# A change to a kernel

A Trainium2 kernel in Tile. Each change is traced through the code before it is run; then its result is given, and at the end why.

## The inputs

From the reference program:

~~~python
D_MODEL = 1024
BATCH = 1
SEQ = 2048
DEPTH = 1
D_MIX = D_MODEL
S5_WIDTH = D_MIX // 4
S5_GROUP = 16
S5_GROUPS = S5_WIDTH // S5_GROUP
S5_STATE = 64
S5_MIN_DECAY = 1e-4
GLA_WIDTH = D_MIX // 2
GLA_HEADS = 4
GLA_DV = GLA_WIDTH // GLA_HEADS
GLA_DK = GLA_DV // 2
GLA_KEY_WIDTH = GLA_HEADS * GLA_DK
GLA_GATE_RANK = 16
GLA_TAU = 16.0
GLA_CHUNK = 64
LRU_WIDTH = D_MIX - S5_WIDTH - GLA_WIDTH
LRU_BLOCKS = 8
LRU_BLOCK = LRU_WIDTH // LRU_BLOCKS
LRU_CONV = 4
LRU_C = 8.0
D_FF = 4 * D_MODEL
DEEPNORM_ALPHA = (2 * DEPTH) ** 0.25
DEEPNORM_BETA = (8 * DEPTH) ** -0.25
LN_EPS = 1e-5
RMS_EPS = 1e-6
SPLIT_SIZES = (S5_WIDTH, GLA_KEY_WIDTH, GLA_KEY_WIDTH, GLA_WIDTH, GLA_WIDTH,
               GLA_GATE_RANK, LRU_WIDTH, LRU_WIDTH)
D_IN = sum(SPLIT_SIZES)
kernel_name = 'hymba_style_s5_gla_rglru_deepnorm'
_first_inputs = setup_inputs
_narrow_inputs = setup_inputs
~~~

The reference program's inputs, by name, type and shape:

~~~text
x: float32 [1, 2048, 1024]
ln_in_g: float32 [1024]
ln_in_b: float32 [1024]
w_in: float32 [1, 1024, 2320]
s5_lambda_re: float32 [1, 16, 64]
s5_lambda_im: float32 [1, 16, 64]
s5_log_dt: float32 [1, 16]
s5_b_re: float32 [1, 16, 64, 16]
s5_b_im: float32 [1, 16, 64, 16]
s5_c_re: float32 [1, 16, 16, 64]
s5_c_im: float32 [1, 16, 16, 64]
s5_d: float32 [1, 256]
s5_w_glu: float32 [1, 256, 256]
gla_w_gate_up: float32 [1, 16, 256]
gla_b_gate: float32 [1, 256]
gla_norm_g: float32 [1, 128]
lru_conv_w: float32 [1, 4, 256]
lru_conv_b: float32 [1, 256]
lru_w_r: float32 [1, 8, 32, 32]
lru_b_r: float32 [1, 256]
lru_w_i: float32 [1, 8, 32, 32]
lru_b_i: float32 [1, 256]
lru_lambda: float32 [1, 256]
w_out: float32 [1, 1024, 1024]
ln1_g: float32 [1, 1024]
ln1_b: float32 [1, 1024]
mlp_w1: float32 [1, 1024, 4096]
mlp_w2: float32 [1, 4096, 1024]
ln2_g: float32 [1, 1024]
ln2_b: float32 [1, 1024]
~~~

## The kernel

This version passes the check below. Parts that the changes do not touch are left out, as marked.

~~~python
import math
from contextlib import ExitStack
import concourse.bass as bass
import concourse.tile as tile
from concourse import mybir
from concourse.masks import make_identity
from concourse._compat import with_exitstack
F32 = mybir.dt.float32
F32R = mybir.dt.float32r
I32 = mybir.dt.int32
AF = mybir.ActivationFunctionType
ALU = mybir.AluOpType
P = 128
SEQ = 2048
D = 1024
KD = D // P
DFF = 4096
ALPHA = 2.0 ** 0.25
LN_EPS = 1e-5
RMS_EPS = 1e-6
TAU_INV = 1.0 / 16.0
BLK = 512
NBLK = SEQ // BLK
C_U, C_Q, C_K, C_V, C_R, C_GZ, C_LX, C_LG = 0, 256, 512, 768, 1280, 1792, 1808, 2064
NCH = SEQ // 8
# ... lines 26 to 33 left out
):
    nc = tc.nc
    V, S, G, T = nc.vector, nc.scalar, nc.gpsimd, nc.tensor
    PSUM = bass.MemoryType.PSUM
# ... lines 38 to 40 left out
    w1_v = mlp_w1[0].rearrange("(k p) f -> p k f", p=P)
    def load(dst, src):
        nc.sync.dma_start(dst, src)
    def store(dst, src):
        nc.sync.dma_start(dst, src)
    def gload(dst, src):
        nc.gpsimd.dma_start(dst, src)
    gstore = gload
    const = ctx.enter_context(tc.tile_pool(name="const", bufs=1))
    dram = ctx.enter_context(tc.tile_pool(name="dram", bufs=1, space=bass.MemoryType.DRAM))
    actp = ctx.enter_context(tc.tile_pool(name="actp", bufs=1))
    wp = ctx.enter_context(tc.tile_pool(name="wp", bufs=4))
    rowp = ctx.enter_context(tc.tile_pool(name="rowp", bufs=2))
    wst = ctx.enter_context(tc.tile_pool(name="wst", bufs=2))
    gbp = ctx.enter_context(tc.tile_pool(name="gbp", bufs=2))
    smallp = ctx.enter_context(tc.tile_pool(name="smallp", bufs=4))
    ps_mm = ctx.enter_context(tc.tile_pool(name="ps_mm", bufs=4, space=PSUM))
    ps_tp = ctx.enter_context(tc.tile_pool(name="ps_tp", bufs=2, space=PSUM))
    ps_sm = ctx.enter_context(tc.tile_pool(name="ps_sm", bufs=2, space=PSUM))
    h_d = dram.tile([SEQ, D], F32, name="h_d")
    h1_d = dram.tile([SEQ, D], F32, name="h1_d")
    mix_d = dram.tile([KD, P, SEQ], F32, name="mix_d")
    u_d = dram.tile([SEQ, 256], F32, name="u_d")
    y_d = dram.tile([SEQ, 256], F32, name="y_d")
    s5w_d = dram.tile([P, 16, 5, P], F32, name="s5w_d")
    tab_d = dram.tile([P, 16, 2, NCH + 1], F32, name="tab_d")
    ident = const.tile([P, P], F32, name="ident")
    make_identity(nc, ident)
    cst = const.tile([P, 8], F32, name="cst")
# ... lines 70 to 72 left out
    act = actp.tile([P, 2, KD, 2, BLK], F32R, name="act")
    def f(ap):
        return ap.bitcast(F32)
    def split(pair, src):
        S.activation(pair[:, 0], src, AF.Copy)
        V.tensor_tensor(pair[:, 1], src, f(pair[:, 0]), op=ALU.subtract)
    def ln_gb(g_ap, b_ap, nm):
        g_t = gbp.tile([P, D], F32, tag="gb", name=f"g_{nm}")
        b_t = gbp.tile([P, D], F32, tag="gb", name=f"b_{nm}")
        load(g_t, g_ap.partition_broadcast(P))
        load(b_t, b_ap.partition_broadcast(P))
        return g_t, b_t
    def ln_row(r, gb, nm):
        st = smallp.tile([P, 2, 6], F32, tag="lnst", name=f"st_{nm}")
        for c in range(2):
            V.bn_stats(st[:, c, :], r[:, c * 512:(c + 1) * 512])
        mv = smallp.tile([P, 2], F32, tag="lnmv", name=f"mv_{nm}")
        V.bn_aggr(mv, st)
        rs = smallp.tile([P, 2], F32, tag="lnrs", name=f"rs_{nm}")
        V.tensor_scalar(rs[:, 0:1], mv[:, 1:2], LN_EPS, None, op0=ALU.add)
        G.tensor_tensor(rs[:, 1:2], rs[:, 0:1], mhalf_c, op=ALU.pow)
        V.scalar_tensor_tensor(r, r, mv[:, 0:1], gb[0], op0=ALU.subtract, op1=ALU.mult)
        V.scalar_tensor_tensor(r, r, rs[:, 1:2], gb[1], op0=ALU.mult, op1=ALU.add)
    def rows_to_act(r, half, t, nm):
        for kh in range(2):
            tp = ps_tp.tile([P, 4, P], F32, tag="tp", name=f"tp_{nm}_{kh}")
            for j in range(4):
                k = 4 * kh + j
                T.transpose(tp[:, j, :], r[:, k * P:(k + 1) * P], ident)
            hi = act[:, half, 4 * kh:4 * kh + 4, 0, t * P:(t + 1) * P]
            lo = act[:, half, 4 * kh:4 * kh + 4, 1, t * P:(t + 1) * P]
            S.activation(hi, tp, AF.Copy)
            V.tensor_tensor(lo, tp, f(hi), op=ALU.subtract)
    def col2(ap, nm):
        t = const.tile([P, 2], F32, name=nm)
        load(t, ap.rearrange("(c p) -> p c", p=P))
        return t
    gb_in = ln_gb(ln_in_g, ln_in_b, "in")
    def ln_in_rows(b):
        res = []
        for t in range(4):
            tok = b * BLK + t * P
            r = rowp.tile([P, D], F32, tag="row", name=f"xr_{b}_{t}")
            load(r, xf[tok:tok + P, :])
            ln_row(r, gb_in, f"in{b}_{t}")
            store(h_d[tok:tok + P, :], r)
            res.append(r)
        return res
    def unit(shape, srcs, nm):
        st = wst.tile([P] + shape, F32, tag="wst", name=f"st_{nm}")
        for ix, src in srcs:
            load(st[ix], src)
        pr = wp.tile([P, 2] + shape, F32R, tag="w", name=f"w_{nm}")
        split(pr, st)
        return pr
    ALL = slice(None)
    def unit_in(c0, w, k0=0, nk=KD, nm="w", c1=None, w1n=0):
        srcs = [((ALL, ALL, slice(0, w)), w_in_v[:, k0:k0 + nk, c0:c0 + w])]
        if w1n:
            srcs.append(((ALL, ALL, slice(w, w + w1n)), w_in_v[:, k0:k0 + nk, c1:c1 + w1n]))
        return unit([nk, w + w1n], srcs, nm)
    def lru_params():
        pr = {}
        pr["cb"] = col2(lru_conv_b[0], "lcb")
        pr["br"] = col2(lru_b_r[0], "lbr")
        pr["bi"] = col2(lru_b_i[0], "lbi")
        cw = const.tile([P, 2, 4], F32, name="lcw")
        for ct in range(2):
            for j in range(4):
                gload(cw[:, ct, j:j + 1], lru_conv_w[0][j, ct * P:(ct + 1) * P].rearrange("(p o) -> p o", o=1))
        pr["cw"] = cw
        bd = const.tile([P, 2, 2, P], F32, name="lbd")
        V.memset(bd, 0.0)
        for wi, w in enumerate((lru_w_r, lru_w_i)):
            for blk in range(8):
                ct, q = divmod(blk, 4)
                gload(bd[32 * q:32 * q + 32, ct, wi, 32 * q:32 * q + 32], w[0][blk])
        pr["bd"] = bd
        lam = col2(lru_lambda[0], "llam")
        e = const.tile([P, 2], F32, name="lru_e")
        w_ = const.tile([P, 8], F32, name="lru_w")
        V.tensor_scalar(w_[:, 0:2], lam, -1.0, None, op0=ALU.mult)
        V.tensor_tensor(w_[:, 2:4], lam, w_[:, 0:2], op=ALU.min)
        exp_acc(e, w_[:, 2:4], const, "lru", (P, 2))
        V.tensor_scalar(w_[:, 4:6], e, 2.0, None, op0=ALU.add)
        V.reciprocal(w_[:, 4:6], w_[:, 4:6])
        V.tensor_tensor(w_[:, 4:6], w_[:, 4:6], e, op=ALU.mult)
        z = w_[:, 4:6]
        V.tensor_tensor(w_[:, 6:8], z, z, op=ALU.mult)
        z2 = w_[:, 6:8]
        q_ = const.tile([P, 2], F32, name="lru_q")
        cf = [2.0 / (2 * i + 1) for i in range(8)]
        V.tensor_scalar(q_, z2, cf[7], None, op0=ALU.mult)
        for i in range(6, 0, -1):
            V.scalar_tensor_tensor(q_, q_, cf[i], z2, op0=ALU.add, op1=ALU.mult)
        V.scalar_tensor_tensor(q_, q_, cf[0], z, op0=ALU.add, op1=ALU.mult)
        c4 = const.tile([P, 2], F32, name="lru_c4")
        V.tensor_scalar(w_[:, 0:2], w_[:, 0:2], 0.0, None, op0=ALU.max)
        V.tensor_tensor(c4, q_, w_[:, 0:2], op=ALU.add)
        V.tensor_scalar(c4, c4, 4.0, None, op0=ALU.mult)
        pr["c4"] = c4
        c8n = const.tile([P, 2], F32, name="lru_c8n")
        V.tensor_scalar(c8n, c4, -2.0, None, op0=ALU.mult)
        pr["c8n"] = c8n
        carry = const.tile([P, 2], F32, name="lru_carry")
        V.memset(carry, 0.0)
        pr["carry"] = carry
        return pr
    MAGIC = 12582912.0
    def exp_acc(dst, src, pool, nm, shape):
        a = [pool.tile(list(shape), F32, name=f"ea{i}_{nm}") for i in range(4)]
        ni = pool.tile(list(shape), I32, name=f"eai_{nm}")
        xc, n, r, p = a
        V.tensor_scalar(xc, src, -88.0, 88.3, op0=ALU.max, op1=ALU.min)
        V.tensor_scalar(n, xc, 1.0 / math.log(2.0), MAGIC, op0=ALU.mult, op1=ALU.add)
        V.tensor_scalar(n, n, MAGIC, None, op0=ALU.subtract)
        V.scalar_tensor_tensor(r, n, -0.693359375, xc, op0=ALU.mult, op1=ALU.add)
        V.scalar_tensor_tensor(r, n, 2.12194440e-4, r, op0=ALU.mult, op1=ALU.add)
        V.tensor_scalar(p, r, 1.0 / 5040.0, None, op0=ALU.mult)
        for c in (1.0 / 720.0, 1.0 / 120.0, 1.0 / 24.0, 1.0 / 6.0, 0.5, 1.0):
            V.scalar_tensor_tensor(p, p, c, r, op0=ALU.add, op1=ALU.mult)
        V.tensor_scalar(ni, n, 127.0, 8388608.0, op0=ALU.add, op1=ALU.mult)
        V.tensor_scalar(p, p, 1.0, None, op0=ALU.add)
        V.tensor_tensor(dst, p, ni.bitcast(F32), op=ALU.mult)
    def gla_params():
        pr = {}
        bg = const.tile([P, 2], F32, name="gbg")
        gload(bg, gla_b_gate[0].rearrange("(c p) -> p c", p=P))
        pr["bg"] = bg
        ng = const.tile([P, 1], F32, name="gng")
        gload(ng, gla_norm_g[0].rearrange("(p o) -> p o", o=1))
        pr["ng"] = ng
        wgu = const.tile([16, 256], F32, name="wgu")
        gload(wgu, gla_w_gate_up[0])
        pr["wgu"] = wgu
        cm = const.tile([P, 4, 64], F32, name="cmask")
        V.memset(cm, 1.0)
        V.memset(cm[:, :, 0:1], 0.0)
        pr["cm"] = cm
        mk = const.tile([P, 1, 1, 64], I32, name="mk")
        mf = const.tile([P, 64], F32, name="mf")
        V.memset(mf, 1.0)
        for q in range(2):
            G.affine_select(mf[64 * q:64 * q + 64, :], mf[64 * q:64 * q + 64, :], pattern=[[1, 64]],
                            compare_op=ALU.is_ge, fill=0.0, base=0, channel_multiplier=-1)
        V.tensor_copy(mk[:, 0, 0, :], mf)
        pr["mk"] = mk
        lz = const.tile([P, 4, 2, 64], F32, name="lz")
        scb = const.tile([P, 2, 2, P], F32, name="scb")
        kz = const.tile([P, 2, 2, P], F32, name="kz")
        G.memset(lz, 0.0)
        G.memset(scb, 0.0)
        G.memset(kz, 0.0)
        pr["lz"], pr["scb"], pr["kz"] = lz, scb, kz
        return pr
    s5 = {}
    s5["rho"] = const.tile([P, 16], F32, name="s5rho")
    s5["carry"] = const.tile([P, 16], F32, name="s5carry")
    s5["apr"] = const.tile([P, 16, 9], F32, name="s5apr")
    s5["api"] = const.tile([P, 16, 9], F32, name="s5api")
    s5["bb1"] = None
    def dup_load(dst, src_pg):
        gload(dst[0:64], src_pg)
        gload(dst[64:128], src_pg)
    def s5_setup1(pool):
        def t16(nm):
            return pool.tile([P, 16], F32, name=f"s5_{nm}")
        def TT(o_, a, b, op):
            V.tensor_tensor(o_, a, b, op=op)
        lr, li, dtb, dt = t16("lr"), t16("li"), t16("dtb"), t16("dt")
        dup_load(lr, s5_lambda_re[0].rearrange("g p -> p g"))
        dup_load(li, s5_lambda_im[0].rearrange("g p -> p g"))
        gload(dtb, s5_log_dt[0].partition_broadcast(P))
        exp_acc(dt, dtb, pool, "dt", (P, 16))
        V.tensor_scalar(lr, lr, -1e-4, None, op0=ALU.min)
        lrdt, th, mag = t16("lrdt"), t16("th"), t16("mag")
# ... lines 249 to 267 left out
        ni = pool.tile([P, 16], I32, name="s5_ni")
        b0 = pool.tile([P, 16], I32, name="s5_b0")
        b1 = pool.tile([P, 16], I32, name="s5_b1")
# ... lines 271 to 324 left out
        b_1 = pool.tile([P, 16, 16], F32, name="s5_b1t")
        b_2 = pool.tile([P, 16, 16], F32, name="s5_b2t")
        tb = pool.tile([P, 16, 16], F32, name="s5_tb")
        br_v = s5_b_re[0].rearrange("g p c -> p g c")
        bi_v = s5_b_im[0].rearrange("g p c -> p g c")
        gload(b_1[0:64], br_v)
        gload(b_1[64:128], bi_v)
        gload(b_2[0:64], bi_v)
        gload(b_2[64:128], br_v)
        frb = fr.unsqueeze(2).to_broadcast([P, 16, 16])
        fib = fi.unsqueeze(2).to_broadcast([P, 16, 16])
        bb1, bb2 = s5["bb1"], s5["bb2"]
# ... lines 337 to 343 left out
        c1p, c2p = s5["c1p"], s5["c2p"]
        for hf in range(2):
            for o_, (a, b) in ((c1p, (s5_c_re, s5_c_im)), (c2p, (s5_c_im, s5_c_re))):
                ct_ = pool.tile([P, P], F32, tag="s5_cst", name="s5_cst")
                gload(ct_[:, 0:64], a[0][8 * hf:8 * hf + 8].rearrange("g c p -> (g c) p"))
                gload(ct_[:, 64:128], b[0][8 * hf:8 * hf + 8].rearrange("g c p -> (g c) p"))
                tp = ps_tp.tile([P, P], F32, tag="tp", name="s5_ctp")
# ... lines 351 to 354 left out
        lb = pool.tile([P, 16, 2, 17], F32, name="s5_lb")
        la = pool.tile([P, 16, 2, 17], F32, name="s5_la")
        wp_ = pool.tile([P, 16, 2, 8], F32, name="s5_wp")
        wq_ = pool.tile([P, 16, 2, 8], F32, name="s5_wq")
        def square(oc, os, ic, is_):
            TT(t1, ic, ic, ALU.mult)
            TT(t2, is_, is_, ALU.mult)
            TT(z, ic, is_, ALU.mult)
            TT(oc, t1, t2, ALU.subtract)
            V.tensor_scalar(os, z, 2.0, None, op0=ALU.mult)
        for _ in range(3):
# ... lines 366 to 385 left out
        for g in range(16):
            tb4 = pool.tile([P, 2, NCH + 1], F32, tag="s5_tab", name="s5_tab")
            p_ = pool.tile([P, 16, 16], F32, tag="s5_p", name="s5_p")
            q_ = pool.tile([P, 16, 16], F32, tag="s5_q", name="s5_q")
# ... lines 390 to 402 left out
            V.tensor_copy(tb4[:, 0, NCH:NCH + 1], la[:, g, 0, 16:17])
            V.tensor_scalar(tb4[:, 1, NCH:NCH + 1], la[:, g, 1, 16:17], -1.0, None, op0=ALU.mult)
            gstore(tab_d[:, g], tb4)
            if g % 2 == 1:
                yield
    def s5_setup2(pool):
        def TT(o_, a, b, op):
            V.tensor_tensor(o_, a, b, op=op)
        bb1, bb2, c1p, c2p = s5["bb1"], s5["bb2"], s5["c1p"], s5["c2p"]
        apr, api = s5["apr"], s5["api"]
        dsk = pool.tile([16, 16], F32, name="s5_dsk")
        gload(dsk, s5_d[0].rearrange("(g c) -> c g", c=16))
        aps = pool.tile([P, 16, 9], F32, name="s5_aps")
        V.tensor_copy(aps, api)
        V.tensor_scalar(aps[0:64], aps[0:64], -1.0, None, op0=ALU.mult)
        for bt in range(8):
            gs = slice(2 * bt, 2 * bt + 2)
            w5 = pool.tile([P, 2, 5, P], F32, tag="s5_w5", name="s5_w5", bufs=1)
            xa = pool.tile([P, 2, 8, 16], F32, tag="s5_xa", name="s5_xa")
            xb = pool.tile([P, 2, 9, 16], F32, tag="s5_xb", name="s5_xb")
            o1 = pool.tile([P, 2, 9, 16], F32, tag="s5_o1", name="s5_o1")
# ... lines 424 to 433 left out
            xr = pool.tile([P, 2, 8, 16], F32, tag="s5_xr", name="s5_xr")
            for d in range(8):
                V.tensor_copy(xr[:, :, 7 - d, :], xa[:, :, d, :])
            tp = ps_tp.tile([P, 2, P], F32, tag="tp", name="s5_xtp")
# ... lines 438 to 457 left out
            tps = ps_sm.tile([16, 2, P], F32, tag="sm", name="s5_tps")
# ... lines 459 to 462 left out
            tf = pool.tile([16, 2, P], F32, tag="s5_tf", name="s5_tf")
# ... lines 464 to 469 left out
            for i in range(8):
                gload(w5[16 * i:16 * i + 16, :, 2, 16 * i:P], tf[:, :, 0:P - 16 * i])
            gstore(s5w_d[:, gs], w5)
            yield
    gla = {}
    lru = {}
    def lru_unit(b, ct, xl, lg):
        pr = lru["p"]
        for s in range(2):
            o = 256 * s
            nm = f"{b}_{ct}_{s}"
            xc = lru["pool"].tile([P, 256], F32, tag="l_xc", name=f"xc_{nm}")
            V.tensor_scalar(xc, xl[:, o + 3:o + 259], pr["cw"][:, ct, 3:4], pr["cb"][:, ct:ct + 1],
                            op0=ALU.mult, op1=ALU.add)
            for j in range(3):
                V.scalar_tensor_tensor(xc, xl[:, o + j:o + j + 256], pr["cw"][:, ct, j:j + 1], xc,
                                       op0=ALU.mult, op1=ALU.add)
            ps = ps_sm.tile([P, 2, 256], F32, tag="sm", name=f"lps_{nm}")
            for wi in range(2):
                T.matmul(ps[:, wi, :], pr["bd"][:, ct, wi, :], xc, start=True, stop=True)
            rt = lru["pool"].tile([P, 256], F32, tag="l_r", name=f"lr_{nm}")
            gi = lru["pool"].tile([P, 256], F32, tag="l_gi", name=f"lgi_{nm}")
            pt = lru["pool"].tile([P, 256], F32, tag="l_p", name=f"lp_{nm}")
            S.activation(rt, ps[:, 0, :], AF.Sigmoid, bias=pr["br"][:, ct:ct + 1])
            S.activation(gi, ps[:, 1, :], AF.Sigmoid, bias=pr["bi"][:, ct:ct + 1])
            S.activation(pt, rt, AF.Exp, scale=pr["c8n"][:, ct:ct + 1])
            S.activation(rt, rt, AF.Tanh, scale=pr["c4"][:, ct:ct + 1])
            V.tensor_tensor(xc, xc, gi, op=ALU.mult)
            S.activation(gi, rt, AF.Sqrt)
            V.scalar_tensor_tensor(rt, pt, 1.0, rt, op0=ALU.add, op1=ALU.mult)
            V.scalar_tensor_tensor(xc, pt, 1.0, xc, op0=ALU.add, op1=ALU.mult)
            V.tensor_scalar(rt, rt, -1.0, 1.0, op0=ALU.mult, op1=ALU.add)
            V.tensor_tensor(xc, xc, gi, op=ALU.mult)
            V.tensor_tensor_scan(gi, rt, xc, pr["carry"][:, ct:ct + 1], op0=ALU.mult, op1=ALU.add)
            V.tensor_copy(pr["carry"][:, ct:ct + 1], gi[:, 255:256])
            V.tensor_tensor(gi, gi, lg[:, o:o + 256], op=ALU.mult)
            tok = b * BLK + o
            gstore(mix_d[6 + ct][:, tok:tok + 256], gi)
    def gla_unit(b, hp, s, q, k, v, gzT, sr, st):
# ... lines 509 to 511 left out
        nm = f"{b}_{hp}_{s}"
        pg = ps_sm.tile([P, 256], F32, tag="sm", name=f"pg_{nm}")
        T.matmul(pg, pr["wgu"][:, hp * P:hp * P + P], gzT[0:16, o:o + 256], start=True, stop=True)
        a_ = pool.tile([P, 256], F32, tag="g_a", name=f"ga_{nm}")
        b_ = pool.tile([P, 256], F32, tag="g_b", name=f"gb_{nm}")
        c_ = pool.tile([P, 256], F32, tag="g_c", name=f"gc_{nm}")
        d_ = pool.tile([P, 256], F32, tag="g_d", name=f"gd_{nm}")
        bg = pr["bg"][:, hp:hp + 1]
        S.activation(c_, pg, AF.Abs, bias=bg)
        V.tensor_scalar(b_, pg, bg, 0.0, op0=ALU.add, op1=ALU.min)
# ... lines 522 to 524 left out
        V.tensor_tensor_scan(a_, pr["cm"].rearrange("p c i -> p (c i)"), b_, 0.0, op0=ALU.mult, op1=ALU.add)
# ... lines 526 to 531 left out
        dec = smallp.tile([P, 4], F32, tag="g_dec", name=f"dec_{nm}")
# ... lines 533 to 540 left out
        ps = ps_sm.tile([P, 2, 2, 64], F32, tag="sm", name=f"gps_{nm}")
# ... lines 542 to 544 left out
        kt = ps_tp.tile([P, 2, P], F32, tag="tp", name=f"kt_{nm}")
# ... lines 546 to 554 left out
        up = ps_sm.tile([P, 4, P], F32, tag="sm", name=f"up_{nm}")
# ... lines 556 to 561 left out
        for c in range(4):
            states.append(st)
            ns = pool.tile([P, P], F32, tag=f"g_s", name=f"gs_{nm}_{c}", bufs=6)
# ... lines 565 to 569 left out
        ov = ps_sm.tile([P, 2, 2, P], F32, tag="sm", name=f"ov_{nm}")
# ... lines 571 to 579 left out
        ss = smallp.tile([P, 4], F32, tag="g_ss", name=f"ss_{nm}")
        on = pool.tile([P, 2, 2, P], F32, tag="g_on", name=f"on_{nm}")
# ... lines 582 to 588 left out
        ot = ps_tp.tile([P, 2, 2, P], F32, tag="tp", name=f"ot_{nm}")
# ... lines 590 to 592 left out
        mo = pool.tile([P, 2, 256], F32, tag="g_mo", name=f"mo_{nm}")
        tok = b * BLK + o
        for h in range(2):
            V.scalar_tensor_tensor(mo[:, h, :], ot[:, h].rearrange("p t i -> p (t i)"), pr["ng"],
                                   sr[h][:, o:o + 256], op0=ALU.mult, op1=ALU.mult)
            gstore(mix_d[2 + 2 * hp + h][:, tok:tok + 256], mo[:, h, :])
        return st
    def s5_batch(sb, bt):
        pool = s5["pool"]
        nm = f"{sb}_{bt}"
        t0 = sb * 1024
        k0 = sb * P
        w5 = pool.tile([P, 2, 5, P], F32, tag="s_w5", name=f"w5_{nm}")
        gload(w5, s5w_d[:, 2 * bt:2 * bt + 2])
        tb = pool.tile([P, 2, 2, P + 1], F32, tag="s_tab", name=f"tab_{nm}")
        gload(tb, tab_d[:, 2 * bt:2 * bt + 2, :, k0:k0 + P + 1])
        uk = pool.tile([P, 8, 32], F32, tag="s_u", name=f"uk_{nm}", bufs=2)
        gload(uk, u_d[t0:t0 + 1024, 32 * bt:32 * bt + 32].rearrange("(k j) c -> k j c", j=8))
        ug = pool.tile([P, 2, 8, 16], F32, tag="s_ug", name=f"ug_{nm}")
        S.activation(ug.rearrange("k g j c -> k j g c"), uk.rearrange("k j (g c) -> k j g c", c=16), AF.Copy)
        tp = ps_tp.tile([P, 2, P], F32, tag="tp", name=f"utp_{nm}")
        for j in range(2):
            T.transpose(tp[:, j, :], ug[:, j].rearrange("k j c -> k (j c)"), ident)
        uT = pool.tile([P, 2, P], F32, tag="s_uT", name=f"uT_{nm}")
        S.activation(uT, tp, AF.Copy)
        ps = ps_sm.tile([P, 2, 2, P], F32, tag="sm", name=f"sw_{nm}")
        for w in range(2):
            for j in range(2):
                T.matmul(ps[:, w, j, :], w5[:, j, w, :], uT[:, j, :], start=True, stop=True)
        m1 = pool.tile([P, 2, P], F32, tag="s_m1", name=f"m1_{nm}")
        m2 = pool.tile([P, 2, P], F32, tag="s_m2", name=f"m2_{nm}")
        gt = pool.tile([P, 2, P + 1], F32, tag="s_g", name=f"gt_{nm}")
        V.tensor_tensor(m1, ps[:, 0], tb[:, :, 0, 1:P + 1], op=ALU.mult)
        V.tensor_tensor(m2, ps[:, 1], tb[:, :, 1, 1:P + 1], op=ALU.mult)
        V.tensor_tensor(m1, m1, m2, op=ALU.add)
        cr = s5["carry"][:, 2 * bt:2 * bt + 2]
        V.tensor_copy(gt[:, :, 0], cr)
        for j in range(2):
            g = 2 * bt + j
            V.tensor_tensor_scan(gt[:, j, 1:P + 1], s5["rho"][:, g:g + 1].to_broadcast([P, P]), m1[:, j, :],
                                 s5["carry"][:, g:g + 1], op0=ALU.mult, op1=ALU.add)
        V.tensor_copy(cr, gt[:, :, P])
        V.tensor_tensor(m1, gt[:, :, 0:P], tb[:, :, 0, 0:P], op=ALU.mult)
        V.tensor_tensor(m2, gt[:, :, 0:P], tb[:, :, 1, 0:P], op=ALU.mult)
        py = ps_sm.tile([P, 2, P], F32, tag="sm", name=f"py_{nm}")
        for j in range(2):
            T.matmul(py[:, j, :], uT[:, j, :], w5[:, j, 2, :], start=True, stop=False)
            T.matmul(py[:, j, :], m1[:, j, :], w5[:, j, 3, :], start=False, stop=False)
            T.matmul(py[:, j, :], m2[:, j, :], w5[:, j, 4, :], start=False, stop=True)
        yk = pool.tile([P, 8, 2, 16], F32, tag="s_yk", name=f"yk_{nm}")
        S.activation(yk.rearrange("k j g c -> k g j c"), py.rearrange("k g (j c) -> k g j c", c=16),
                     AF.Gelu_apprx_tanh)
        gstore(y_d[t0:t0 + 1024, 32 * bt:32 * bt + 32].rearrange("(k j) c -> k j c", j=8),
              yk.rearrange("k j g c -> k j (g c)"))
    def s5_glu(sb):
        pool = s5["pool"]
        for q in range(4):
            tok = sb * 1024 + 256 * q
            nm = f"{sb}_{q}"
            tp = ps_tp.tile([P, 2, 256], F32, tag="tp", name=f"ytp_{nm}")
            for t in range(2):
                yr = pool.tile([P, 256], F32, tag="s_yr", name=f"yr_{nm}")
                gload(yr, y_d[tok + t * P:tok + t * P + P, :])
                for hf in range(2):
                    T.transpose(tp[:, hf, t * P:t * P + P], yr[:, hf * P:hf * P + P], ident)
            yT = pool.tile([P, 2, 256], F32, tag="s_yT", name=f"yT_{nm}")
            S.activation(yT, tp, AF.Copy)
            ps = ps_sm.tile([P, 2, 256], F32, tag="sm", name=f"glu_{nm}")
            for ct in range(2):
                for hf in range(2):
                    T.matmul(ps[:, ct, :], s5["wglu"][:, hf, ct * P:ct * P + P], yT[:, hf, :],
                             start=(hf == 0), stop=(hf == 1))
            sg = pool.tile([P, 2, 256], F32, tag="s_sg", name=f"sg_{nm}")
            S.activation(sg, ps, AF.Sigmoid)
            V.tensor_tensor(sg, sg, yT, op=ALU.mult)
            for ct in range(2):
                gstore(mix_d[ct][:, tok:tok + 256], sg[:, ct, :])
    def mm3(ps, lhs, rhs, first, last):
        T.matmul(ps, lhs[0], rhs[0], start=first, stop=False)
        T.matmul(ps, lhs[0], rhs[1], start=False, stop=False)
        T.matmul(ps, lhs[1], rhs[0], start=False, stop=last)
    def proj_T(units, half, nm):
        ps = ps_mm.tile([P, BLK], F32, tag="mm", name=f"pz_{nm}")
        i = 0
        for un, k0, nk in units:
            for k in range(nk):
                mm3(ps, (un[:, 0, k, :], un[:, 1, k, :]),
                    (act[:, half, k0 + k, 0, :], act[:, half, k0 + k, 1, :]), i == 0, i == KD - 1)
                i += 1
        return ps
    def proj_rows(units, half, t, n, nm):
        ps = ps_mm.tile([P, n], F32, tag="mm", name=f"pr_{nm}")
        i = 0
        tk = slice(t * P, t * P + P)
        for un, k0, nk in units:
            for k in range(nk):
                mm3(ps, (act[:, half, k0 + k, 0, tk], act[:, half, k0 + k, 1, tk]),
                    (un[:, 0, k, :], un[:, 1, k, :]), i == 0, i == KD - 1)
                i += 1
        return ps
    zpool = tc.tile_pool(name="glap", bufs=1)
    gpool = zpool.__enter__()
    lpool_cm = tc.tile_pool(name="lrup", bufs=1)
    lpool = lpool_cm.__enter__()
    gla["pool"] = gpool
    lru["pool"] = lpool
    rows = ln_in_rows(0)
    for t in range(4):
        rows_to_act(rows[t], 0, t, f"h0_{t}")
    lru["p"] = lru_params()
    gla["p"] = gla_params()
    wglu = const.tile([P, 2, 256], F32, name="wglu")
    load(wglu, s5_w_glu[0].rearrange("(h p) c -> p h c", p=P))
    s5["wglu"] = wglu
    su0_cm = tc.tile_pool(name="s5su0", bufs=1)
    su0 = su0_cm.__enter__()
    for nm in ("bb1", "bb2", "c1p", "c2p"):
        s5[nm] = su0.tile([P, 16, 16], F32, name=f"s5{nm}")
    su1_cm = tc.tile_pool(name="s5su1", bufs=1)
    su1 = s5_setup1(su1_cm.__enter__())
    bg_state = {"gen": su1, "stage": 0, "cm": su1_cm}
    def background():
        if bg_state["stage"] > 1:
            return
        try:
            next(bg_state["gen"])
        except StopIteration:
            bg_state["cm"].__exit__(None, None, None)
            bg_state["stage"] += 1
            if bg_state["stage"] == 1:
                bg_state["cm"] = tc.tile_pool(name="s5su2", bufs=1)
                bg_state["gen"] = s5_setup2(bg_state["cm"].__enter__())
            else:
                su0_cm.__exit__(None, None, None)
                bg_state["cm"] = tc.tile_pool(name="s5p", bufs=1)
                s5["pool"] = bg_state["cm"].__enter__()
# ... lines 729 to 731 left out
    def evac_lx(b, ct, ps):
        xl = lpool.tile([P, BLK + 3], F32, tag="l_x", name=f"xl_{b}_{ct}", bufs=2)
        if b == 0:
            V.memset(xl[:, 0:3], 0.0)
        else:
            V.tensor_copy(xl[:, 0:3], lru_halo[ct])
        S.activation(xl[:, 3:BLK + 3], ps, AF.Copy)
        ha = smallp.tile([P, 3], F32, tag=f"l_halo{ct}", name=f"halo_{b}_{ct}", bufs=2)
        V.tensor_copy(ha, xl[:, BLK:BLK + 3])
        lru_halo[ct] = ha
        return xl
    def group_lru(sb, ct):
        ux = unit_in(C_LX + ct * P, P, nm=f"lx{ct}_{sb}")
        ug = unit_in(C_LG + ct * P, P, nm=f"lg{ct}_{sb}")
        for half in range(2):
            b = 2 * sb + half
            xl = evac_lx(b, ct, proj_T([(ux, 0, KD)], half, f"lx{ct}_{b}"))
            pg = proj_T([(ug, 0, KD)], half, f"lg{ct}_{b}")
            lg = lpool.tile([P, BLK], F32, tag="l_g", name=f"lg_{b}_{ct}", bufs=2)
            S.activation(lg, pg, AF.Gelu_apprx_tanh)
            lru_unit(b, ct, xl, lg)
            background()
    def group_v(sb, hp):
        c0 = C_V + 256 * hp
        if hp == 0:
            units = [(unit_in(c0, 256, k0, nk, f"v0_{sb}_{k0}", C_GZ, 16), k0, nk)
                     for k0, nk in ((0, 3), (3, 3), (6, 2))]
        else:
            units = [(unit_in(c0, 256, k0, 4, f"v1_{sb}_{k0}"), k0, 4) for k0 in (0, 4)]
        for half in range(2):
            b = 2 * sb + half
            v = gpool.tile([P, 4, 256], F32, tag="g_v", name=f"v_{b}_{hp}", bufs=2)
            z["v", b, hp] = v
            if hp == 0:
                gr = gpool.tile([P, 4, 16], F32, tag="g_gr", name=f"gr_{b}")
                gzp = ps_tp.tile([16, BLK], F32, tag="tp", name=f"gzp_{b}")
            for t in range(4):
                ps = proj_rows(units, half, t, 272 if hp == 0 else 256, f"v{hp}_{b}_{t}")
                S.activation(v[:, t, :], ps[:, 0:256], AF.Copy)
                if hp == 0:
                    S.activation(gr[:, t, :], ps[:, 256:272], AF.Copy)
                    T.transpose(gzp[:, t * P:t * P + P], gr[:, t, :], ident)
            if hp == 0:
                gzT = gpool.tile([16, BLK], F32, tag="g_gz", name=f"gzT_{b}", bufs=2)
                S.activation(gzT, gzp, AF.Copy)
                z["gz", b] = gzT
            background()
    def group_qk(sb, hp):
        uq = unit_in(C_Q + hp * P, P, nm=f"q{hp}_{sb}")
        uk = unit_in(C_K + hp * P, P, nm=f"k{hp}_{sb}")
        for half in range(2):
            b = 2 * sb + half
            for nm, un, sc in (("q", uq, 0.125), ("k", uk, 1.0)):
                ps = proj_T([(un, 0, KD)], half, f"{nm}{hp}_{b}")
                t = gpool.tile([P, BLK], F32, tag=f"g_{nm}", name=f"{nm}_{b}_{hp}", bufs=2)
                S.activation(t, ps, AF.Copy, scale=sc)
                z[nm, b, hp] = t
            background()
    def group_r(sb, hp):
        us = [unit_in(C_R + (2 * hp + h) * P, P, nm=f"r{2 * hp + h}_{sb}") for h in range(2)]
        for half in range(2):
            b = 2 * sb + half
            sr = []
            for h in range(2):
                ps = proj_T([(us[h], 0, KD)], half, f"r{2 * hp + h}_{b}")
                t = gpool.tile([P, BLK], F32, tag="g_sr", name=f"sr_{b}_{hp}_{h}", bufs=3)
                S.activation(t, ps, AF.Silu)
                sr.append(t)
            for s in range(2):
                gstate[hp] = gla_unit(b, hp, s, z["q", b, hp], z["k", b, hp], z["v", b, hp], z["gz", b], sr,
                                      gstate[hp])
            background()
    def group_u(sb):
        units = [(unit_in(C_U, 256, k0, 4, f"u_{sb}_{k0}"), k0, 4) for k0 in (0, 4)]
        for half in range(2):
            b = 2 * sb + half
            for t in range(4):
                ps = proj_rows(units, half, t, 256, f"u_{b}_{t}")
                ur = smallp.tile([P, 256], F32, tag="u_row", name=f"ur_{b}_{t}", bufs=2)
                S.activation(ur, ps, AF.Copy)
                tok = b * BLK + t * P
                gstore(u_d[tok:tok + P, :], ur)
    rows1 = ln_in_rows(1)
    for t in range(4):
        rows_to_act(rows1[t], 1, t, f"h1_{t}")
    group_lru(0, 0)
    group_lru(0, 1)
    group_v(0, 0)
    group_qk(0, 0)
    group_r(0, 0)
    group_v(0, 1)
    group_qk(0, 1)
    rows2 = ln_in_rows(2)
    group_r(0, 1)
    group_u(0)
    while bg_state["stage"] < 2:
        background()
    for t in range(4):
        rows_to_act(rows2[t], 0, t, f"h2_{t}")
    rows3 = ln_in_rows(3)
    for t in range(4):
        rows_to_act(rows3[t], 1, t, f"h3_{t}")
    for bt in range(8):
        s5_batch(0, bt)
    s5_glu(0)
    group_u(1)
    for bt in range(8):
        s5_batch(1, bt)
    group_v(1, 0)
    s5_glu(1)
    group_qk(1, 0)
    group_r(1, 0)
    group_v(1, 1)
    group_qk(1, 1)
    group_r(1, 1)
    group_lru(1, 0)
    group_lru(1, 1)
    bg_state["cm"].__exit__(None, None, None)
    lpool_cm.__exit__(None, None, None)
    zpool.__exit__(None, None, None)
    rowb_cm = tc.tile_pool(name="rowb", bufs=5)
    rowb = rowb_cm.__enter__()
    gb1 = ln_gb(ln1_g[0], ln1_b[0], "ln1")
    for b in range(NBLK):
        half = b % 2
        for k in range(0, KD, 2):
            st = wst.tile([P, 2, BLK], F32, tag="wst", name=f"mx_{b}_{k}")
# ... lines 859 to 862 left out
        for t in range(4):
            r = rowb.tile([P, D], F32, tag="rowb", name=f"hr_{b}_{t}")
# ... lines 865 to 867 left out
        for dh in range(2):
            ds_ = slice(dh * 512, dh * 512 + 512)
            pss = [ps_mm.tile([P, 512], F32, tag="mm", name=f"po_{b}_{dh}_{t}") for t in range(4)]
# ... lines 871 to 886 left out
    hidp = ctx.enter_context(tc.tile_pool(name="hidp", bufs=6))
    accp = ctx.enter_context(tc.tile_pool(name="accp", bufs=8))
    gb2 = None
    FB = 256
    NFB = DFF // FB
    def load_h1T(sb):
        for half in range(2):
            for t in range(4):
                tok = (2 * sb + half) * BLK + t * P
                r = rowp.tile([P, D], F32, tag="row", name=f"h1r_{sb}_{half}_{t}")
                load(r, h1_d[tok:tok + P, :])
                rows_to_act(r, half, t, f"h1T{sb}_{half}_{t}")
    load_h1T(0)
    for sb in range(2):
        accs = []
        for t in range(8):
            a = accp.tile([P, D], F32, tag="acc", name=f"acc_{sb}_{t}")
# ... lines 904 to 908 left out
        for fb in range(NFB):
# ... lines 910 to 914 left out
            for th in range(2):
                for fi in range(2):
                    ps = ps_mm.tile([P, BLK], F32, tag="mm", name=f"ph_{sb}_{fb}_{th}_{fi}")
# ... lines 918 to 920 left out
                    hd = hidp.tile([P, 2, BLK], F32R, tag="hid", name=f"hid_{sb}_{fb}_{th}_{fi}")
                    rl = hidp.tile([P, BLK], F32, tag="rl", name=f"rl_{sb}_{fb}_{th}_{fi}", bufs=2)
# ... lines 923 to 933 left out
            for t in range(8):
                th, tt = divmod(t, 4)
                tk = slice(tt * P, tt * P + P)
                for dh in range(2):
                    ds_ = slice(dh * 512, dh * 512 + 512)
                    ps = ps_mm.tile([P, 512], F32, tag="mm", name=f"pf_{sb}_{fb}_{t}_{dh}")
# ... lines 940 to 952 left out
_INS = ['x', 'ln_in_g', 'ln_in_b', 'w_in', 's5_lambda_re', 's5_lambda_im', 's5_log_dt',
# ... lines 954 to 957 left out
_OUTS = [((1, 2048, 1024), 'float32')]
def kernel(**inputs):
# ... lines 960 to 966 left out
    for name in _INS:
        a = _np.ascontiguousarray(inputs[name])
        arrays[f"in_{name}_dram"] = a
        args.append(nc.dram_tensor(f"in_{name}_dram", a.shape, _mybir.dt.from_np(a.dtype), kind="ExternalInput").ap())
    for i, (shape, dtype) in enumerate(_OUTS):
        dt = _mybir.dt.from_np(_np.dtype(dtype))
        args.append(nc.dram_tensor(f"out_{i}_dram", shape, dt, kind="ExternalOutput").ap())
# ... lines 974 to 979 left out
~~~

## The check

Each version is built for the chip and then run in the instruction-level simulator with its race detector on. The run must end, and the outputs must be finite and agree with the reference within bounds. A version can fail by a data race, a semaphore race, a deadlock, NaN or inf, wrong values, a read of memory that it has not written, or a refusal by the build. The simulator fills memory that was never written with NaN and refuses most reads of bytes that still belong to an earlier tile. Tile gives a tile its slot at its first write; tiles of one tag take their slots in the order in which the code first writes them, while other ready work may be reordered; a deadlock over slots is found when the kernel is built.

## Change 1, to the kernel above

~~~diff
--- before.py
+++ after.py
@@ -108,16 +108,14 @@
         load(t, ap.rearrange("(c p) -> p c", p=P))
         return t
     gb_in = ln_gb(ln_in_g, ln_in_b, "in")
-    def ln_in_rows(b):
-        res = []
+    def fill_act(b):
         for t in range(4):
             tok = b * BLK + t * P
             r = rowp.tile([P, D], F32, tag="row", name=f"xr_{b}_{t}")
             load(r, xf[tok:tok + P, :])
             ln_row(r, gb_in, f"in{b}_{t}")
             store(h_d[tok:tok + P, :], r)
-            res.append(r)
-        return res
+            rows_to_act(r, b % 2, t, f"h{b}_{t}")
     def unit(shape, srcs, nm):
         st = wst.tile([P] + shape, F32, tag="wst", name=f"st_{nm}")
         for ix, src in srcs:
@@ -139,14 +137,14 @@
         cw = const.tile([P, 2, 4], F32, name="lcw")
         for ct in range(2):
             for j in range(4):
-                gload(cw[:, ct, j:j + 1], lru_conv_w[0][j, ct * P:(ct + 1) * P].rearrange("(p o) -> p o", o=1))
+                load(cw[:, ct, j:j + 1], lru_conv_w[0][j, ct * P:(ct + 1) * P].rearrange("(p o) -> p o", o=1))
         pr["cw"] = cw
         bd = const.tile([P, 2, 2, P], F32, name="lbd")
         V.memset(bd, 0.0)
         for wi, w in enumerate((lru_w_r, lru_w_i)):
             for blk in range(8):
                 ct, q = divmod(blk, 4)
-                gload(bd[32 * q:32 * q + 32, ct, wi, 32 * q:32 * q + 32], w[0][blk])
+                load(bd[32 * q:32 * q + 32, ct, wi, 32 * q:32 * q + 32], w[0][blk])
         pr["bd"] = bd
         lam = col2(lru_lambda[0], "llam")
         e = const.tile([P, 2], F32, name="lru_e")
@@ -197,13 +195,13 @@
     def gla_params():
         pr = {}
         bg = const.tile([P, 2], F32, name="gbg")
-        gload(bg, gla_b_gate[0].rearrange("(c p) -> p c", p=P))
+        load(bg, gla_b_gate[0].rearrange("(c p) -> p c", p=P))
         pr["bg"] = bg
         ng = const.tile([P, 1], F32, name="gng")
-        gload(ng, gla_norm_g[0].rearrange("(p o) -> p o", o=1))
+        load(ng, gla_norm_g[0].rearrange("(p o) -> p o", o=1))
         pr["ng"] = ng
         wgu = const.tile([16, 256], F32, name="wgu")
-        gload(wgu, gla_w_gate_up[0])
+        load(wgu, gla_w_gate_up[0])
         pr["wgu"] = wgu
         cm = const.tile([P, 4, 64], F32, name="cmask")
         V.memset(cm, 1.0)
@@ -232,8 +230,8 @@
     s5["api"] = const.tile([P, 16, 9], F32, name="s5api")
     s5["bb1"] = None
     def dup_load(dst, src_pg):
-        gload(dst[0:64], src_pg)
-        gload(dst[64:128], src_pg)
+        load(dst[0:64], src_pg)
+        load(dst[64:128], src_pg)
     def s5_setup1(pool):
         def t16(nm):
             return pool.tile([P, 16], F32, name=f"s5_{nm}")
@@ -242,7 +240,7 @@
         lr, li, dtb, dt = t16("lr"), t16("li"), t16("dtb"), t16("dt")
         dup_load(lr, s5_lambda_re[0].rearrange("g p -> p g"))
         dup_load(li, s5_lambda_im[0].rearrange("g p -> p g"))
-        gload(dtb, s5_log_dt[0].partition_broadcast(P))
+        load(dtb, s5_log_dt[0].partition_broadcast(P))
         exp_acc(dt, dtb, pool, "dt", (P, 16))
         V.tensor_scalar(lr, lr, -1e-4, None, op0=ALU.min)
         lrdt, th, mag = t16("lrdt"), t16("th"), t16("mag")
@@ -327,10 +325,10 @@
         tb = pool.tile([P, 16, 16], F32, name="s5_tb")
         br_v = s5_b_re[0].rearrange("g p c -> p g c")
         bi_v = s5_b_im[0].rearrange("g p c -> p g c")
-        gload(b_1[0:64], br_v)
-        gload(b_1[64:128], bi_v)
-        gload(b_2[0:64], bi_v)
-        gload(b_2[64:128], br_v)
+        load(b_1[0:64], br_v)
+        load(b_1[64:128], bi_v)
+        load(b_2[0:64], bi_v)
+        load(b_2[64:128], br_v)
         frb = fr.unsqueeze(2).to_broadcast([P, 16, 16])
         fib = fi.unsqueeze(2).to_broadcast([P, 16, 16])
         bb1, bb2 = s5["bb1"], s5["bb2"]
@@ -345,8 +343,8 @@
         for hf in range(2):
             for o_, (a, b) in ((c1p, (s5_c_re, s5_c_im)), (c2p, (s5_c_im, s5_c_re))):
                 ct_ = pool.tile([P, P], F32, tag="s5_cst", name="s5_cst")
-                gload(ct_[:, 0:64], a[0][8 * hf:8 * hf + 8].rearrange("g c p -> (g c) p"))
-                gload(ct_[:, 64:128], b[0][8 * hf:8 * hf + 8].rearrange("g c p -> (g c) p"))
+                load(ct_[:, 0:64], a[0][8 * hf:8 * hf + 8].rearrange("g c p -> (g c) p"))
+                load(ct_[:, 64:128], b[0][8 * hf:8 * hf + 8].rearrange("g c p -> (g c) p"))
                 tp = ps_tp.tile([P, P], F32, tag="tp", name="s5_ctp")
                 T.transpose(tp, ct_, ident)
                 V.tensor_copy(o_[:, 8 * hf:8 * hf + 8, :].rearrange("p g c -> p (g c)"), tp)
@@ -402,7 +400,7 @@
             V.scalar_tensor_tensor(os, p_, -1.0, q_, op0=ALU.mult, op1=ALU.subtract)
             V.tensor_copy(tb4[:, 0, NCH:NCH + 1], la[:, g, 0, 16:17])
             V.tensor_scalar(tb4[:, 1, NCH:NCH + 1], la[:, g, 1, 16:17], -1.0, None, op0=ALU.mult)
-            gstore(tab_d[:, g], tb4)
+            store(tab_d[:, g], tb4)
             if g % 2 == 1:
                 yield
     def s5_setup2(pool):
@@ -411,13 +409,13 @@
         bb1, bb2, c1p, c2p = s5["bb1"], s5["bb2"], s5["c1p"], s5["c2p"]
         apr, api = s5["apr"], s5["api"]
         dsk = pool.tile([16, 16], F32, name="s5_dsk")
-        gload(dsk, s5_d[0].rearrange("(g c) -> c g", c=16))
+        load(dsk, s5_d[0].rearrange("(g c) -> c g", c=16))
         aps = pool.tile([P, 16, 9], F32, name="s5_aps")
         V.tensor_copy(aps, api)
         V.tensor_scalar(aps[0:64], aps[0:64], -1.0, None, op0=ALU.mult)
         for bt in range(8):
             gs = slice(2 * bt, 2 * bt + 2)
-            w5 = pool.tile([P, 2, 5, P], F32, tag="s5_w5", name="s5_w5", bufs=1)
+            w5 = pool.tile([P, 2, 5, P], F32, tag="s5_w5", name="s5_w5", bufs=2)
             xa = pool.tile([P, 2, 8, 16], F32, tag="s5_xa", name="s5_xa")
             xb = pool.tile([P, 2, 9, 16], F32, tag="s5_xb", name="s5_xb")
             o1 = pool.tile([P, 2, 9, 16], F32, tag="s5_o1", name="s5_o1")
@@ -468,8 +466,8 @@
                                        tf[:, j, 0:16], op0=ALU.mult, op1=ALU.add)
             V.memset(w5[:, :, 2, :], 0.0)
             for i in range(8):
-                gload(w5[16 * i:16 * i + 16, :, 2, 16 * i:P], tf[:, :, 0:P - 16 * i])
-            gstore(s5w_d[:, gs], w5)
+                load(w5[16 * i:16 * i + 16, :, 2, 16 * i:P], tf[:, :, 0:P - 16 * i])
+            store(s5w_d[:, gs], w5)
             yield
     gla = {}
     lru = {}
@@ -602,9 +600,9 @@
         nm = f"{sb}_{bt}"
         t0 = sb * 1024
         k0 = sb * P
-        w5 = pool.tile([P, 2, 5, P], F32, tag="s_w5", name=f"w5_{nm}")
+        w5 = pool.tile([P, 2, 5, P], F32, tag="s_w5", name=f"w5_{nm}", bufs=2)
         gload(w5, s5w_d[:, 2 * bt:2 * bt + 2])
-        tb = pool.tile([P, 2, 2, P + 1], F32, tag="s_tab", name=f"tab_{nm}")
+        tb = pool.tile([P, 2, 2, P + 1], F32, tag="s_tab", name=f"tab_{nm}", bufs=2)
         gload(tb, tab_d[:, 2 * bt:2 * bt + 2, :, k0:k0 + P + 1])
         uk = pool.tile([P, 8, 32], F32, tag="s_u", name=f"uk_{nm}", bufs=2)
         gload(uk, u_d[t0:t0 + 1024, 32 * bt:32 * bt + 32].rearrange("(k j) c -> k j c", j=8))
@@ -644,14 +642,14 @@
                      AF.Gelu_apprx_tanh)
         gstore(y_d[t0:t0 + 1024, 32 * bt:32 * bt + 32].rearrange("(k j) c -> k j c", j=8),
               yk.rearrange("k j g c -> k j (g c)"))
-    def s5_glu(sb):
+    def s5_glu(sb, q):
         pool = s5["pool"]
-        for q in range(4):
+        if True:
             tok = sb * 1024 + 256 * q
             nm = f"{sb}_{q}"
             tp = ps_tp.tile([P, 2, 256], F32, tag="tp", name=f"ytp_{nm}")
             for t in range(2):
-                yr = pool.tile([P, 256], F32, tag="s_yr", name=f"yr_{nm}")
+                yr = pool.tile([P, 256], F32, tag="s_ug", name=f"yr_{nm}")
                 gload(yr, y_d[tok + t * P:tok + t * P + P, :])
                 for hf in range(2):
                     T.transpose(tp[:, hf, t * P:t * P + P], yr[:, hf * P:hf * P + P], ident)
@@ -696,41 +694,37 @@
     lpool = lpool_cm.__enter__()
     gla["pool"] = gpool
     lru["pool"] = lpool
-    rows = ln_in_rows(0)
-    for t in range(4):
-        rows_to_act(rows[t], 0, t, f"h0_{t}")
+    fill_act(0)
     lru["p"] = lru_params()
     gla["p"] = gla_params()
     wglu = const.tile([P, 2, 256], F32, name="wglu")
     load(wglu, s5_w_glu[0].rearrange("(h p) c -> p h c", p=P))
     s5["wglu"] = wglu
-    su0_cm = tc.tile_pool(name="s5su0", bufs=1)
-    su0 = su0_cm.__enter__()
-    for nm in ("bb1", "bb2", "c1p", "c2p"):
-        s5[nm] = su0.tile([P, 16, 16], F32, name=f"s5{nm}")
-    su1_cm = tc.tile_pool(name="s5su1", bufs=1)
-    su1 = s5_setup1(su1_cm.__enter__())
-    bg_state = {"gen": su1, "stage": 0, "cm": su1_cm}
-    def background():
-        if bg_state["stage"] > 1:
-            return
-        try:
-            next(bg_state["gen"])
-        except StopIteration:
-            bg_state["cm"].__exit__(None, None, None)
-            bg_state["stage"] += 1
-            if bg_state["stage"] == 1:
-                bg_state["cm"] = tc.tile_pool(name="s5su2", bufs=1)
-                bg_state["gen"] = s5_setup2(bg_state["cm"].__enter__())
-            else:
-                su0_cm.__exit__(None, None, None)
-                bg_state["cm"] = tc.tile_pool(name="s5p", bufs=1)
-                s5["pool"] = bg_state["cm"].__enter__()
+    def s5_work():
+        with tc.tile_pool(name="s5su0", bufs=1) as su0:
+            for nm in ("bb1", "bb2", "c1p", "c2p"):
+                s5[nm] = su0.tile([P, 16, 16], F32, name=f"s5{nm}")
+            with tc.tile_pool(name="s5su1", bufs=1) as su1:
+                yield from s5_setup1(su1)
+            with tc.tile_pool(name="s5su2", bufs=1) as su2:
+                yield from s5_setup2(su2)
+        with tc.tile_pool(name="s5p", bufs=1) as s5["pool"]:
+            for sb in range(2):
+                for bt in range(8):
+                    s5_batch(sb, bt)
+                    yield
+                for q in range(4):
+                    s5_glu(sb, q)
+                    yield
+    s5_gen = s5_work()
+    def background(n=1):
+        for _ in range(n):
+            next(s5_gen, None)
     z = {}
     lru_halo = {}
     gstate = {0: None, 1: None}
     def evac_lx(b, ct, ps):
-        xl = lpool.tile([P, BLK + 3], F32, tag="l_x", name=f"xl_{b}_{ct}", bufs=2)
+        xl = lpool.tile([P, BLK + 3], F32, tag="l_x", name=f"xl_{b}_{ct}", bufs=1)
         if b == 0:
             V.memset(xl[:, 0:3], 0.0)
         else:
@@ -740,25 +734,25 @@
         V.tensor_copy(ha, xl[:, BLK:BLK + 3])
         lru_halo[ct] = ha
         return xl
-    def group_lru(sb, ct):
+    def col_lru(sb, ct):
         ux = unit_in(C_LX + ct * P, P, nm=f"lx{ct}_{sb}")
         ug = unit_in(C_LG + ct * P, P, nm=f"lg{ct}_{sb}")
-        for half in range(2):
+        def do(half):
             b = 2 * sb + half
             xl = evac_lx(b, ct, proj_T([(ux, 0, KD)], half, f"lx{ct}_{b}"))
             pg = proj_T([(ug, 0, KD)], half, f"lg{ct}_{b}")
-            lg = lpool.tile([P, BLK], F32, tag="l_g", name=f"lg_{b}_{ct}", bufs=2)
+            lg = lpool.tile([P, BLK], F32, tag="l_g", name=f"lg_{b}_{ct}")
             S.activation(lg, pg, AF.Gelu_apprx_tanh)
             lru_unit(b, ct, xl, lg)
-            background()
-    def group_v(sb, hp):
+        return do
+    def col_v(sb, hp):
         c0 = C_V + 256 * hp
         if hp == 0:
             units = [(unit_in(c0, 256, k0, nk, f"v0_{sb}_{k0}", C_GZ, 16), k0, nk)
                      for k0, nk in ((0, 3), (3, 3), (6, 2))]
         else:
             units = [(unit_in(c0, 256, k0, 4, f"v1_{sb}_{k0}"), k0, 4) for k0 in (0, 4)]
-        for half in range(2):
+        def do(half):
             b = 2 * sb + half
             v = gpool.tile([P, 4, 256], F32, tag="g_v", name=f"v_{b}_{hp}", bufs=2)
             z["v", b, hp] = v
@@ -770,40 +764,42 @@
                 S.activation(v[:, t, :], ps[:, 0:256], AF.Copy)
                 if hp == 0:
                     S.activation(gr[:, t, :], ps[:, 256:272], AF.Copy)
+            if hp == 0:
+                for t in range(4):
                     T.transpose(gzp[:, t * P:t * P + P], gr[:, t, :], ident)
-            if hp == 0:
                 gzT = gpool.tile([16, BLK], F32, tag="g_gz", name=f"gzT_{b}", bufs=2)
                 S.activation(gzT, gzp, AF.Copy)
                 z["gz", b] = gzT
-            background()
-    def group_qk(sb, hp):
+        return do
+    def col_qk(sb, hp):
         uq = unit_in(C_Q + hp * P, P, nm=f"q{hp}_{sb}")
         uk = unit_in(C_K + hp * P, P, nm=f"k{hp}_{sb}")
-        for half in range(2):
+        def do(half):
             b = 2 * sb + half
             for nm, un, sc in (("q", uq, 0.125), ("k", uk, 1.0)):
                 ps = proj_T([(un, 0, KD)], half, f"{nm}{hp}_{b}")
                 t = gpool.tile([P, BLK], F32, tag=f"g_{nm}", name=f"{nm}_{b}_{hp}", bufs=2)
                 S.activation(t, ps, AF.Copy, scale=sc)
                 z[nm, b, hp] = t
-            background()
-    def group_r(sb, hp):
+        return do
+    def col_r(sb, hp):
         us = [unit_in(C_R + (2 * hp + h) * P, P, nm=f"r{2 * hp + h}_{sb}") for h in range(2)]
-        for half in range(2):
+        def do(half):
             b = 2 * sb + half
             sr = []
             for h in range(2):
                 ps = proj_T([(us[h], 0, KD)], half, f"r{2 * hp + h}_{b}")
-                t = gpool.tile([P, BLK], F32, tag="g_sr", name=f"sr_{b}_{hp}_{h}", bufs=3)
+                t = gpool.tile([P, BLK], F32, tag="g_sr", name=f"sr_{b}_{hp}_{h}", bufs=2)
                 S.activation(t, ps, AF.Silu)
                 sr.append(t)
             for s in range(2):
                 gstate[hp] = gla_unit(b, hp, s, z["q", b, hp], z["k", b, hp], z["v", b, hp], z["gz", b], sr,
                                       gstate[hp])
-            background()
-    def group_u(sb):
+                background()
+        return do
+    def col_u(sb):
         units = [(unit_in(C_U, 256, k0, 4, f"u_{sb}_{k0}"), k0, 4) for k0 in (0, 4)]
-        for half in range(2):
+        def do(half):
             b = 2 * sb + half
             for t in range(4):
                 ps = proj_rows(units, half, t, 256, f"u_{b}_{t}")
@@ -811,42 +807,36 @@
                 S.activation(ur, ps, AF.Copy)
                 tok = b * BLK + t * P
                 gstore(u_d[tok:tok + P, :], ur)
-    rows1 = ln_in_rows(1)
-    for t in range(4):
-        rows_to_act(rows1[t], 1, t, f"h1_{t}")
-    group_lru(0, 0)
-    group_lru(0, 1)
-    group_v(0, 0)
-    group_qk(0, 0)
-    group_r(0, 0)
-    group_v(0, 1)
-    group_qk(0, 1)
-    rows2 = ln_in_rows(2)
-    group_r(0, 1)
-    group_u(0)
-    while bg_state["stage"] < 2:
-        background()
-    for t in range(4):
-        rows_to_act(rows2[t], 0, t, f"h2_{t}")
-    rows3 = ln_in_rows(3)
-    for t in range(4):
-        rows_to_act(rows3[t], 1, t, f"h3_{t}")
-    for bt in range(8):
-        s5_batch(0, bt)
-    s5_glu(0)
-    group_u(1)
-    for bt in range(8):
-        s5_batch(1, bt)
-    group_v(1, 0)
-    s5_glu(1)
-    group_qk(1, 0)
-    group_r(1, 0)
-    group_v(1, 1)
-    group_qk(1, 1)
-    group_r(1, 1)
-    group_lru(1, 0)
-    group_lru(1, 1)
-    bg_state["cm"].__exit__(None, None, None)
+        return do
+    def group(sb, cols, between=None):
+        for half in range(2):
+            for do in cols:
+                do(half)
+                background(nbg[sb])
+            if between is not None:
+                between(half)
+    nbg = (2, 1)
+    g0 = [col_u(0), col_qk(0, 0)]
+    fill_act(1)
+    group(0, g0)
+    group(0, [col_v(0, 0)])
+    group(0, [col_r(0, 0)])
+    group(0, [col_lru(0, 0)])
+    group(0, [col_v(0, 1)])
+    group(0, [col_qk(0, 1)])
+    group(0, [col_r(0, 1), col_lru(0, 1)], lambda half: fill_act(2 + half))
+    group(1, [col_u(1), col_qk(1, 0)])
+    group(1, [col_v(1, 0)])
+    group(1, [col_r(1, 0)])
+    group(1, [col_v(1, 1)])
+    group(1, [col_qk(1, 1)])
+    group(1, [col_r(1, 1)])
+    group(1, [col_lru(1, 0)])
+    group(1, [col_lru(1, 1)])
+    left = 0
+    for _ in s5_gen:
+        left += 1
+    print("S5 pieces left over:", left)
     lpool_cm.__exit__(None, None, None)
     zpool.__exit__(None, None, None)
     rowb_cm = tc.tile_pool(name="rowb", bufs=5)
~~~

### Trace

1. The diff, hunk by hunk.
   - `ln_in_rows` becomes `fill_act`: `rowp` tag "row" and `act`, with `rows_to_act` inside the loop.
   - LRU, GLA and S5 parameter loads and the setup stores move from `gload`/`gstore` to `load`/`store` (SP queue).
   - `s5_w5` takes 2 slots; `s_w5` and `s_tab` take 2 slots.
   - `s5_glu(sb, q)` handles one quarter; `yr` moves from tag "s_yr" to "s_ug".
   - The staged `background` becomes the generator `s5_work`, which also yields the S5 batches and GLU quarters; `background(n)` advances it.
   - `l_x` and `l_g` drop to 1 slot, `g_sr` to 2.
   - The `group_*` functions become `col_*`, which load weights and return `do(half)`; the gate transposes leave the first `t` loop.
   - The driver is rewritten: `group`, `nbg = (2, 1)`, a new column order, and a drain loop at the end.

2. `fill_act`: for each t, one "row" tile is loaded, normalised, stored and transposed. Two slots carry one live tile at a time. `fill_act(0)` and `fill_act(1)` write halves 0 and 1. Does `fill_act(2)` overwrite half 0 too soon? It runs in `between(0)`, after `col_r(0, 1)` and `col_lru(0, 1)` have done half 0. Every other sb 0 column comes earlier in the list. `fill_act(3)` is likewise after the last half 1 use. Tile orders the overwrite after the traced reads.

3. Moved DMAs: is any illegal on SP? Sources and destinations are F32 both sides, with no accumulation and no transpose flag, so the cast and accumulate limits that the Trainium skill ties to SWDGE do not apply. The lambda load has about 64 x 16 elements, far below 65,535 descriptors per engine. The `w5` blocks start at partition 16*i with partitions in dim 0. Tile supplies the waits between these DMAs and their producers.

4. Space, per partition. In `s5p`, the extra `s_w5` slot is 2*5*128*4 = 5120 bytes. The extra `s_tab` slot is 2*2*129*4 = 2064, or 2080 if padded to 32. `s_yr` leaves 256*4 = 1024. Removed elsewhere: `l_x` 515*4 = 2060 (2080 padded), `l_g` 2048, `g_sr` 2048. Padded growth is 5120 + 2080 - 1024 = 6176, and the saving is 2080 + 2048 + 2048 = 6176, so the change is zero. During setup2 the growth is 5120 against the same saving. Space closes.

5. Reduced slots. `xl` and `lg` are each used by one `lru_unit` before the next `do` writes them. The halo sits in separate `smallp` tags. `sr` holds h = 0 and h = 1, exactly two slots, both released after the two `gla_unit` calls. "s_ug" is 2*8*16 = 256 floats, the same as `yr`; batch and GLU tiles follow one another. These close.

6. Weight slots: `wp` has 4. `[col_u(0), col_qk(0, 0)]` takes 2 + 2. `[col_v(0, 0)]` takes 3. `[col_r(0, 1), col_lru(0, 1)]` takes 2 + 2, as does the first sb 1 group. Inside any `group` call no further "w" tile is written, since the S5 work takes no tile from `wp`. No cycle arises.

7. q, k, v and gz have 2 slots each for b and b + 1. The order u, qk, v, r and then v, qk, r consumes each pair before rewriting it. `gz` of b = 0 and 1 is last read in `col_r(0, 1)` and next written in `col_v(1, 0)`. Interior lines of `gla_unit` are left out; the sequence of its calls is still hp 0, hp 1, hp 0, hp 1, so demand on the six "g_s" slots does not alter. The delayed `gzp` transposes read four written slices of `gr`.

8. Pool nesting: su0 contains su1, then su2; then `s5p` opens, and all lie above `lpool`. The last loop drains the generator before `lpool_cm` exits. That is last in, first out.

9. New ordering: who writes `u_d` before `s5_batch` reads it? The reader is `gload(uk, u_d[t0:t0 + 1024, ...])` with t0 = 1024 for sb = 1. The only writer of rows 1024 to 2047 is `col_u(1)`, in `group(1, [col_u(1), col_qk(1, 0)])`. The old driver ran `group_u(1)` before `s5_batch(1, bt)` explicitly. The new generator has no such gate.

10. Generator pieces from printed yields. `s5_setup1` yields for g = 1, 3, ..., 15: 8. `s5_setup2` yields for bt = 0..7: 8. By the printed yields alone, calls 1 to 16 are setup. By the same count calls 17 to 24 are `s5_batch(0, 0..7)` and calls 25 to 28 `s5_glu(0, 0..3)`. By that count call 29 is `s5_batch(1, 0)`.

11. Calls made in sb 0, two after each `do`, plus two inside each `col_r` `do`:
   - [u, qk]: 2*2*2 = 8.
   - v00: 4, total 12.
   - r00: per half 2 + 2, total 20.
   - lru00: total 24.
   - v01: total 28.
   - qk01: calls 29 to 32.
   - [r01, lru01]: per half 4 + 2, total 44.
   `col_u(1)` finishes half 0 just before call 45 and half 1 just before call 47. Call 29 falls after `col_qk(0, 1)` half 0, before `fill_act(2)` has even produced the activations for those rows. By the printed yields all 12 pieces of sb 1 are calls 29 to 40, all too early.

12. Could left-out lines add yields? `s5_setup2` and `s5_setup1` are partly left out; 18 further yields would be needed to push `s5_batch(1, 0)` to call 47. The printed lines show none of them.

13. Does Tile repair this? Its dependencies follow traced order: the read of `u_d[1024:2048]` is recorded first, and the later `gstore(u_d...)` becomes a write after a read. The read therefore takes bytes no instruction has written, on every schedule. For sb = 0 the read is sound: `col_u(0)` half 1 is traced before call 5, and the first batch is no earlier than call 17. `tab_d` and `s5w_d` are also written by the setup calls, ahead of the first batch.

14. Weighing: slots, space, legality and `act` reuse close. The certain fault is the S5 work for the second half of the sequence running before `col_u(1)` writes its input in DRAM. It is a read of never-written memory; the NaN fill would be its consequence. The residual doubt is unprinted yields in the setup. The forecast is failure by an unwritten read.

Verdict before the run: it reads memory that it has not written, or goes out of bounds (chance of passing: 17 in 100).

### Result

The version produced NaN or inf.

~~~text
NonfiniteError: u_d_90 has 32768 nan elements, 100%
~~~

## Trying a fix

Steps 9, 11 and 13 found this fault. `u_d_90` is `u_d`; 32768 elements are the 1024 rows by 32 columns that one `gload(uk, ...)` takes, and 100% NaN fits rows 1024 to 2047, which `s5_batch(1, 0)` reads.

~~~diff
--- before.py
+++ after.py
@@ -711,4 +711,6 @@
         with tc.tile_pool(name="s5p", bufs=1) as s5["pool"]:
             for sb in range(2):
+                while s5.get("u_rows", 0) < 1024 * (sb + 1):
+                    yield
                 for bt in range(8):
                     s5_batch(sb, bt)
@@ -808,4 +810,5 @@
                 tok = b * BLK + t * P
                 gstore(u_d[tok:tok + P, :], ur)
+            s5["u_rows"] = tok + P
         return do
     def group(sb, cols, between=None):
~~~

The count reaches 1024 before call 17 and 2048 before call 47. The calls after the last piece of sb 0, up to call 46, now only yield, and the 12 pieces of sb 1 take calls 47 to 58, after their input is traced. The final drain cannot spin, since the count is 2048 by then. Pool sizes and nesting stay as they are. The remaining risk is a slot cycle or wrong value that the NaN hid, in left-out lines; it looks small. Chance of passing: 88 in 100.

The patched version passed the check.

The run confirms that the checked program passes once the S5 batches of sb 1 wait; the patched version was not run on a chip. The patch cures the fault and adds no more order than needed, since each batch reads all 1024 rows of its sequence half. It gives up the early calls that the change gave the S5 pieces of sb 1; from there up to call 46 the calls now only yield. Slot counts, queue moves and the final drain stay as the change set them.

## Why change 1 failed

The rule is Tile's: a producer must be traced before its reader, since dependencies follow traced order and a later store only becomes a write after the read. Before the change the driver protected these lines by calling `group_u(1)` ahead of the `s5_batch(1, bt)` loop. Without a gate in its place, a chip would load whatever DRAM held and compute wrong S5 output (not run).

The trace in hindsight. The forecast of failure and its cause were right, though the verdict named the class as an unwritten read and the result is classed as NaN or inf. Steps 9 to 11 decided it, and the call totals of step 11 recount correctly, as do the 6176 bytes gained and saved in step 4; the call numbers of step 10 count the printed yields alone. Steps 13 and 14 foresaw the order of read and store and the NaN that followed. Step 12 rested on left-out lines of `s5_setup1` and `s5_setup2`; the result bears out that they hold no 18 extra yields. The patched version keeps the slot counts and queue moves, so steps 2 to 8 raise no fault that this check finds.

To carry over. When fixed stages are turned into a generator advanced by a call count, number the calls and the pieces, and check that every DRAM tile a piece reads has its stores traced before that piece's call, especially for the second block of the sequence.
